# Two feed-forward blocks around attention, then gated recurrence and window pooling

A Trainium2 kernel in Tile, and a series of changes to it. Each change is traced through the code, then its result is given.

Activations sit transposed in eight `x` tiles of 128 features by 512 tokens, and weights stream from `wst` in chunks of [128, 1024] through `load()` and `chunk()`. Each chunk that goes through `chunk()` is split into a rounded part `hi` and a remainder `lo`, both F32R, and `mm3` forms a product from three TensorE matmuls that accumulate in one PSUM bank. PSUM is divided into four banks of tag `mm` for the streamed products and four of tag `at` for statistics, broadcasts, transposes and attention. VectorE and ScalarE evacuate the banks and, with GpSimd, do the norms, softmax, gates, scans and pooling, with temporaries in rotating slots of tags such as `w`, `v`, `xs` and `big`. Semaphores are generated from the tracked reads and writes of each tile, and a slot passes to its next tile only when all accessors of the old one are done.

## The inputs

The reference program's inputs, by name, type and shape:

~~~text
x: float32 [1, 512, 1024]
ffn1_norm: float32 [1, 1024]
ffn1_w_gate: float32 [1, 1024, 2816]
ffn1_w_up: float32 [1, 1024, 2816]
ffn1_w_down: float32 [1, 2816, 1024]
mix_norm: float32 [1, 1024]
w_in: float32 [1, 1024, 2856]
nsa_pe_k: float32 [1, 32, 64]
nsa_w1_k: float32 [1, 2048, 128]
nsa_w2_k: float32 [1, 128, 64]
nsa_pe_v: float32 [1, 32, 64]
nsa_w1_v: float32 [1, 2048, 128]
nsa_w2_v: float32 [1, 128, 64]
gla_w_a2: float32 [1, 16, 256]
gla_b_a: float32 [1, 256]
gla_norm: float32 [1, 128]
w_out: float32 [1, 1024, 1024]
ffn2_norm: float32 [1, 1024]
ffn2_w_gate: float32 [1, 1024, 2816]
ffn2_w_up: float32 [1, 1024, 2816]
ffn2_w_down: float32 [1, 2816, 1024]
final_norm: float32 [1024]
norm_pre_g_2: float32 [1, 1024]
w_in_2: float32 [1, 1024, 9232]
conv_qk_w_2: float32 [1, 5, 2048]
conv_qk_b_2: float32 [1, 2048]
b_igate_2: float32 [1, 2, 4]
b_fgate_2: float32 [1, 2, 4]
pool_mix_w_2: float32 [1, 4, 256, 256]
pool_scale_2: float32 [1, 1024]
mlstm_norm_g_2: float32 [1, 1024]
w_proj_pool_2: float32 [1, 1024, 1024]
w_proj_mlstm_2: float32 [1, 1024, 1024]
b_merge_2: float32 [1, 2, 1024]
w_out_2: float32 [1, 1024, 1024]
norm_post_g_2: float32 [1, 1024]
~~~

## The kernel

This version passes the check below. Parts that the changes do not touch are left out, as marked.

~~~python
import math
from contextlib import ExitStack
import numpy as np
import concourse.bass as bass
import concourse.tile as tile
from concourse import mybir
from concourse._compat import with_exitstack
F32 = mybir.dt.float32
F32R = mybir.dt.float32r
I32 = mybir.dt.int32
AF = mybir.ActivationFunctionType
ALU = mybir.AluOpType
AX = mybir.AxisListType
P = 128
T = 512
D = 1024
KT = D // P
FT = 2816 // P
NT = T // P
EPS = 1e-6
NEG = -1e30
SLOPES = [2.0 ** (-(h + 1)) for h in range(8)]
POOL_W = (2, 4, 8, 16)
MM_BANKS = 4
UP = 4
FILL = (0, 2, 4, 6, 8, 10, 13, 16)
VEC = {}
_o = 0
for _n, _c in (("ffn1", 8), ("mix", 8), ("ffn2", 8), ("final", 8), ("pre2", 8),
               ("gla_norm", 1), ("gla_ba", 2), ("conv_w", 80), ("conv_b", 16), ("pool_scale", 8),
               ("mnorm", 8), ("bmerge", 16), ("gate_b", 2), ("edge", 64)):
    VEC[_n] = _o
    _o += _c
NVEC = _o
@with_exitstack
def kernel_body(
    ctx: ExitStack,
    tc: tile.TileContext,
    xT: bass.AP,
    wst: bass.AP,
# ... lines 41 to 44 left out
):
    nc = tc.nc
    pe, act, dve, pool = nc.tensor, nc.scalar, nc.vector, nc.gpsimd
    cp = ctx.enter_context(tc.tile_pool(name="cp", bufs=1))
    wp = ctx.enter_context(tc.tile_pool(name="wp", bufs=3))
    xp = ctx.enter_context(tc.tile_pool(name="xp", bufs=KT))
    tp = ctx.enter_context(tc.tile_pool(name="tp", bufs=2))
    ps = ctx.enter_context(tc.tile_pool(name="ps", bufs=8, space=bass.MemoryType.PSUM))
    def bank(name="bank", tag="at"):
        return ps.tile([P, T], F32, tag=tag, name=name, bufs=MM_BANKS if tag == "mm" else 8 - MM_BANKS)
    def wtmp(name, shape=None):
        return tp.tile(shape or [P, T], F32, tag="w", name=name, bufs=4)
    def vtmp(name, shape=None):
        return tp.tile(shape or [P, T], F32, tag="v", name=name, bufs=4)
    def xs(name, dt=F32R, shape=None):
        return xp.tile(shape or [P, T], dt, tag="xs", name=name, bufs=16)
    vs = cp.tile([P, NVEC], F32, name="vs")
    nc.scalar.dma_start(vs, vec)
    x = [xp.tile([P, T], F32, tag="x", name=f"x{d}") for d in range(KT)]
    def vcol(name, i=0, rows=P):
        c = VEC[name] + i
        return vs[:rows, c:c + 1]
    ones = cp.tile([P, 1], F32, name="ones")
    dve.memset(ones, 1.0)
    ident = cp.tile([P, P], F32, name="ident")
    dve.memset(ident, 1.0)
    pool.affine_select(ident, ident, pattern=[[1, P]], compare_op=ALU.is_equal, fill=0.0,
                       base=0, channel_multiplier=-1)
    identr = cp.tile([P, P], F32R, name="identr")
    dve.tensor_copy(identr, ident)
    state = {"n": 0}
    def load():
        raw = wp.tile([P, 1024], F32, tag="raw", name="raw", bufs=3)
        nc.sync.dma_start(raw, wst[state["n"]])
        state["n"] += 1
        return raw
    def chunk(raw=None):
        raw = raw or load()
        hi = wp.tile([P, 1024], F32R, tag="whi", name="whi")
        lo = wp.tile([P, 1024], F32R, tag="wlo", name="wlo")
        act.copy(hi, raw)
        dve.tensor_sub(lo, raw, hi.bitcast(F32))
        return hi, lo
    class Tiles:
        def __init__(self):
            self.k = 8
        def next(self):
            if self.k == 8:
                self.c = chunk()
                self.k = 0
            k = self.k
            self.k += 1
            return self.c[0][:, k * P:(k + 1) * P], self.c[1][:, k * P:(k + 1) * P]
    def mm3(out, lh, ll, rh, rl, start, stop):
        pe.matmul(out, lh, rh, start=start, stop=False)
        pe.matmul(out, lh, rl, start=False, stop=False)
        pe.matmul(out, ll, rh, start=False, stop=stop)
    def gemm_t(tl, ah, al, name="g"):
        o = bank(name, "mm")
        n = len(ah)
        for k in range(n):
            wh, wl = tl.next()
            mm3(o, wh, wl, ah[k], al[k], k == 0, k == n - 1)
        return o
    def gemm_nat(ah, al, evac):
        c = [chunk(), chunk()]
        for i0 in range(0, NT, 2):
            outs = [bank(f"gn{i0 + i}", "mm") for i in range(2)]
            for k in range(KT):
                hi, lo = c[k // 4]
                cs = slice((k % 4) * 256, (k % 4 + 1) * 256)
                for i in range(2):
                    s = slice((i0 + i) * P, (i0 + i + 1) * P)
                    mm3(outs[i][:, :256], ah[k][:, s], al[k][:, s], hi[:, cs], lo[:, cs],
                        k == 0, k == KT - 1)
            for i in range(2):
                evac(i0 + i, outs[i][:, :256])
    def split(src, g, name, alloc):
        h, l = alloc(name + "h", F32R), alloc(name + "l", F32R)
        split_into(h, l, src, g)
        return h, l
    def split_into(h, l, src, g):
        if g is None:
            act.copy(h, src)
            dve.tensor_sub(l, src, h.bitcast(F32))
        else:
            act.activation(h, src, AF.Copy, scale=g)
            dve.scalar_tensor_tensor(l, src, g, h.bitcast(F32), op0=ALU.mult, op1=ALU.subtract)
    def sq_acc(acc, src, first):
        if first:
            act.activation(acc, src, AF.Square)
        else:
            s = wtmp("sq")
            act.activation(s, src, AF.Square)
            dve.tensor_add(acc, acc, s)
    def sums(acc):
        o = bank("st")
        for i in range(NT):
            pe.matmul(o[:, i:i + 1], acc[:, i * P:(i + 1) * P], ones, start=True, stop=True)
        return o[:, :NT]
    def rsqrt_small(src, scale, name, shape=None):
        sh = shape or [P, NT]
        v = tp.tile(sh, F32, tag=name + "v", name=name + "v")
        dve.tensor_scalar(v, src, scale, EPS, op0=ALU.mult, op1=ALU.add)
        r = tp.tile(sh, F32, tag=name, name=name)
        q = tp.tile(sh, F32, tag=name + "q", name=name + "q")
        dve.tensor_single_scalar(r.bitcast(I32), v.bitcast(I32), 1, op=ALU.logical_shift_right)
        dve.tensor_scalar(r.bitcast(I32), r.bitcast(I32), -1.0, 1597463007.0, op0=ALU.mult, op1=ALU.add)
        for _ in range(3):
            dve.tensor_mul(q, r, r)
            dve.scalar_tensor_tensor(q, q, -0.5, v, op0=ALU.mult, op1=ALU.mult)
            dve.scalar_tensor_tensor(r, q, 1.5, r, op0=ALU.add, op1=ALU.mult)
        return r
    def row_bcast(r, name="rbc"):
        o = bank("bc")
        for i in range(NT):
            pe.matmul(o[:, i * P:(i + 1) * P], r[:, i:i + 1].to_broadcast([P, P]), ident,
                      start=True, stop=True)
        b = tp.tile([P, T], F32, tag=name, name=name)
        act.copy(b, o)
        return b
    def new_acc():
        return tp.tile([P, T], F32, tag="acc", name="acc", bufs=2)
    def ffn(ah, al, stats, evac, first=None):
        with tc.tile_pool(name="hp", bufs=2 * FT) as hp:
            hd = lambda name, dt: hp.tile([P, T], dt, tag="hd", name=name)
            tl = Tiles()
            hh, hl = [], []
            rbc = None
            for f in range(FT):
                if first and f == 0:
                    g, u = first
                else:
                    g = gemm_t(tl, ah, al, "g")
                    u = gemm_t(tl, ah, al, "u")
                if rbc is None:
                    rbc = row_bcast(rsqrt_small(sums(stats()), 1.0 / D, "r"))
                t = wtmp("ft")
                dve.tensor_mul(t, g, rbc)
# ... lines 184 to 190 left out
            for d in range(KT):
                o = gemm_t(tl, hh, hl, "dn")
                dve.scalar_tensor_tensor(x[d], o, 0.5, x[d], op0=ALU.mult, op1=ALU.add)
                evac(d)
    def normed(gname, acc):
        ah, al = [], []
        def evac(d):
            a, b = split(x[d], vcol(gname, d), "x", xs)
            ah.append(a)
            al.append(b)
            sq_acc(acc, x[d], d == 0)
        return ah, al, evac
# ... lines 203 to 223 left out
    zero = cp.tile([P, 1], F32, name="zero")
    dve.tensor_scalar_mul(zero, al[KT - 1][:, :1].bitcast(F32), 0.0)
    def stats1():
        acc = new_acc()
        for d in range(KT):
            s = wtmp("sq") if d else acc
            act.activation(s, x[d], AF.Square, bias=zero)
            if d:
                dve.tensor_add(acc, acc, s)
        return acc
# ... lines 234 to 237 left out
    with ExitStack() as mx:
        mp = mx.enter_context(tc.tile_pool(name="mp", bufs=1))
        mw = mx.enter_context(tc.tile_pool(name="mw", bufs=2))
        def mt(name, dt=F32, shape=None):
            return mp.tile(shape or [P, T], dt, name=name)
# ... lines 243 to 247 left out
        valid = mt("valid", shape=[P, 1])
        pool.memset(valid, 1.0)
        pool.affine_select(valid, valid, pattern=[[0, 1]], compare_op=ALU.is_ge, fill=0.0,
                           base=-31, channel_multiplier=1)
        oo = lambda name: mp.tile([P, 4, T], F32R, tag="oo", name=name, bufs=2)
        ogl = [oo("ogh"), oo("ogl")]
        qa, kc1, kc2 = [], [], []
        qtile = lambda name: mp.tile([P, 2, T], F32R, tag="qa", name=name, bufs=4)
        vn = [mt(f"vn{i}", shape=[P, 2, 2, 66]) for i in range(NT)]
        gts = mt("gts", shape=[P, NT, 8, 3])
        kc = lambda name: mp.tile([P, T], F32, tag="kc", name=name, bufs=2)
        kcv = {n: kc(n + "cT") for n in ("k", "v")}
        r = rsqrt_small(sums(acc), 1.0 / D, "r")
        rbc = row_bcast(r)
        tl = Tiles()
        hid = {}
        cc = mt("cc", F32R, [P, 2, 2, 32])
        vcmp = []
        def compress_blocks(n):
            pe_n = pe_k if n == "k" else pe_v
            blk = [wtmp("blk", [P, 8, 2, 31]) for _ in range(2)]
            for g in range(2):
                st = new_acc()
                src = kcv[n][g * 64:(g + 1) * 64]
                nc.gpsimd.dma_start(st[0:64, :], src)
                nc.gpsimd.dma_start(st[64:128, 0:T - 1], src[:, 1:T])
                for a in range(2):
                    sv = st[:, 16 * a:16 * a + 496].rearrange("p (n j two) -> p two j n", j=8, two=2)[:, 0]
                    dve.tensor_add(blk[a][:, :, g], sv,
                                   pe_n[:, 8 * a:8 * a + 8, None].to_broadcast([P, 8, 31]))
            return blk
        def compress(n, blk):
# ... lines 280 to 285 left out
            hd = mt(f"hid{n}", shape=[P, 2, 1 if n == "k" else 4, 32])
            pool.memset(hd, 0.0)
            act.activation(hd[:, :, 0, :31], o[:, :62].rearrange("p (g n) -> p g n", g=2), AF.Gelu_apprx_tanh)
            if n == "v":
                for q in range(1, 4):
                    pool.tensor_copy(hd[:, :, q, :31], hd[:, :, 0, :31])
            return hd
        def compress_out():
            o = bank("kc")
            pe.matmul(o[:, :64], w2k, hid["k"][:, :, 0], start=True, stop=True)
            split_into(cc[:, :, 0], cc[:, :, 1], o[:, :64].rearrange("p (g n) -> p g n", g=2), None)
            vc = kc("vcmp").rearrange("p (g a s) -> p g a s", g=2, a=4)
            pool.memset(vc, 0.0)
            for g in range(2):
                vcmp.append(vc[:, g])
                o = bank("vc")
                pe.matmul(o[:, :64], hid["v"][:, g].rearrange("p a b -> p (a b)"), w2v, start=True, stop=True)
                for j in range(4):
                    rs = slice(32 * j, 32 * j + 32)
                    act.copy(vcmp[g][rs, j], o[rs, :64])
        with tc.tile_pool(name="gp", bufs=1) as gp:
            def gt(name, shape=None):
                return gp.tile(shape or [P, T], F32, name=name)
            def ga(name, tag="ga", shape=None):
                return gp.tile(shape or [P, T], F32, tag=tag, name=name, bufs=12 if tag == "ga" else 4)
            one64, one128 = ga("one64", "gb"), ga("one128", "gb")
            for o_, st_ in ((one64, 64), (one128, P)):
                pool.memset(o_, 1.0)
                pool.memset(o_[:, 0:T:st_], 0.0)
            gat = ga("gat", shape=[64, T])
            raw = load().rearrange("p (k c) -> p k c", k=KT)
            w = wp.tile([P, 1024], F32R, tag="whi", name="whi").rearrange("p (k c) -> p k c", k=KT)
            act.copy(w[:, :, :64], raw[:, :, :64])
            dve.tensor_sub(w[:, :, 64:], raw[:, :, :64], w[:, :, :64].bitcast(F32))
            o = bank("gat", "mm")
            for k in range(KT):
# ... lines 322 to 386 left out
            S = gt("S", [P, 2, P])
# ... lines 388 to 480 left out
            def vevac(i, o):
                act.activation(vn[i][:, :, :, :64], o.rearrange("p (b g s) -> p b g s", b=2, g=2), AF.Copy,
                               scale=r[:, i:i + 1])
                pool.memset(vn[i][:, :, :, 64:66], 1.0)
# ... lines 485 to 494 left out
        with tc.tile_pool(name="np", bufs=1) as np_:
            dist = np_.tile([P, T], F32, name="dist")
            pool.iota(dist, pattern=[[1, T]], base=-(T - P), channel_multiplier=-1,
                      allow_small_or_imprecise_dtypes=True)
            pool.affine_select(dist, dist, pattern=[[-1, T]], compare_op=ALU.is_ge, fill=NEG,
                               base=T - P, channel_multiplier=1)
            cdist = np_.tile([P, NT, 32], F32, name="cdist")
            pool.iota(cdist, pattern=[[0, NT], [16, 32]], base=0, channel_multiplier=0,
                      allow_small_or_imprecise_dtypes=True)
            dve.tensor_scalar_add(cdist, cdist, 15.5)
            pool.affine_select(cdist, cdist, pattern=[[P, NT], [-16, 32]], compare_op=ALU.is_ge,
                               fill=NEG, base=-31, channel_multiplier=1)
            slope = np_.tile([P, 8], F32, name="slope")
            for h in range(8):
                pool.memset(slope[:, h:h + 1], SLOPES[h])
            on = np_.tile([P, NT, 8, 64], F32, name="on")
            pool.memset(on, 0.0)
            def gla_out(d):
                o = gemm_t(tl, [ogl[0][:, c] for c in range(4)], [ogl[1][:, c] for c in range(4)], "wo")
                dve.tensor_add(x[d], o, x[d])
            GRP = ((3,), (2, 0), (1,))
            OFF = {3: 0, 2: 512, 0: 896, 1: 1024}
            def probs(b, h):
                j, e = h % 4, h // 4
                pm = np_.tile([P, 1280], F32, tag="pm", name="pm", bufs=2)
                mq = mw.tile([P, NT], F32, tag="mq", name="mq", bufs=3)
                for grp in GRP:
                    s = bank("s")
                    for i in grp:
                        n = (i + 1) * P
                        tk = slice(i * P, (i + 1) * P)
                        o = s[:, OFF[i] - OFF[grp[0]]:][:, :n]
                        pe.matmul(o, qa[j][:, e, tk], kc1[b][:, e, :n], start=True, stop=False)
                        pe.matmul(o, qa[j][:, e, tk], kc2[b][:, e, :n], start=False, stop=True)
                        dve.tensor_tensor_reduce(pm[:, OFF[i]:OFF[i] + n], o, dist[:, T - n:], 1.0, -3.0e38,
                                                 ALU.add, ALU.max, mq[:, i:i + 1])
                dve.tensor_scalar_mul(mq, mq, -SLOPES[h])
                for grp in GRP:
                    for i in grp:
                        t = pm[:, OFF[i]:OFF[i] + (i + 1) * P]
                        act.activation(t, t, AF.Exp, scale=SLOPES[h], bias=mq[:, i:i + 1])
                return pm
            def probs_t(pm):
                pt = np_.tile([P, 1280], F32, tag="pt", name="pt", bufs=2)
                for g, grp in enumerate(GRP):
                    o = bank("pT")
                    o0 = OFF[grp[0]]
                    n = sum(i + 1 for i in grp) * P
                    for k in range(n // P):
                        pe.transpose(o[:, k * P:(k + 1) * P], pm[:, o0 + k * P:o0 + (k + 1) * P], ident)
                    (dve.tensor_copy if g == 1 else act.copy)(pt[:, o0:o0 + n], o[:, :n])
                return pt
            def values(b, h, pt):
# ... lines 548 to 555 left out
                cf = mw.tile([P, NT, 1], F32, tag="cf", name="cf")
                dve.reciprocal(cf, o3[:, :, 64:65])
                dve.tensor_mul(cf, cf, gts[:, :, h, b + 1:b + 2])
                t = vtmp("pvt", [P, NT, 64])
                dve.tensor_mul(t, o3[:, :, :64], cf.to_broadcast([P, NT, 64]))
                pool.tensor_add(on[:, :, h], on[:, :, h], t)
            def compressed(i):
                tk = slice(i * P, (i + 1) * P)
                o = bank("cs")
                for h in range(8):
                    j, e = h % 4, h // 4
                    pe.matmul(o[:, h * 64:(h + 1) * 64], qa[j][:, e, tk], cc[:, e].rearrange("p a n -> p (a n)"),
                              start=True, stop=True)
                o4 = o.rearrange("p (h a n) -> p h a n", h=8, a=2)
                sc = np_.tile([P, 8, 32], F32, tag="sc", name="sc", bufs=2)
                dve.tensor_add(sc, o4[:, :, 1], cdist[:, i:i + 1].to_broadcast([P, 8, 32]))
                dve.tensor_add(sc, sc, o4[:, :, 0])
                m8 = mw.tile([P, 8], F32, tag="m8", name="m8")
                dve.reduce_max(m8, sc, axis=AX.X)
                dve.tensor_sub(sc, sc, m8[:, :, None].to_broadcast([P, 8, 32]))
                dve.tensor_mul(sc, sc, slope[:, :, None].to_broadcast([P, 8, 32]))
                act.activation(sc, sc, AF.Exp)
                l8 = mw.tile([P, 8], F32, tag="l8", name="l8")
                dve.reduce_sum(l8, sc, axis=AX.X)
# ... lines 580 to 584 left out
            def compressed_t(sc):
                o = bank("pTc")
                for e in range(2):
                    pe.transpose(o[:, e * P:(e + 1) * P], sc[:, 4 * e:4 * e + 4].rearrange("p a b -> p (a b)"),
                                 ident)
                pt = np_.tile([P, 2, P], F32, tag="ptc", name="ptc", bufs=2)
                act.copy(pt, o[:, :256].rearrange("p (e s) -> p e s", e=2))
                return pt
            def compressed_v(i, pt, l8):
                o = bank("pvc")
                for e in range(2):
                    pe.matmul(o[:, e * 256:(e + 1) * 256], pt[:, e], vcmp[e].rearrange("p a b -> p (a b)"),
                              start=True, stop=True)
                pc = vtmp("pc", [P, 8, 64])
                dve.tensor_mul(pc, o.rearrange("p (h s) -> p h s", h=8), l8[:, :, None].to_broadcast([P, 8, 64]))
                pool.tensor_add(on[:, i], on[:, i], pc)
            no = {}
            def transposed(c):
                o = bank("onT")
                for i in range(NT):
                    pe.transpose(o[:, i * P:(i + 1) * P], on[:, i, 2 * c:2 * c + 2].rearrange("p h s -> p (h s)"), ident)
                no[c] = qtile("no")
                split_into(no[c][:, 0], no[c][:, 1], o, None)
# ... lines 608 to 639 left out
    gain = cp.tile([P, KT], F32, name="gain")
    dve.tensor_mul(gain, vs[:, VEC["final"]:VEC["final"] + KT], vs[:, VEC["pre2"]:VEC["pre2"] + KT])
    def evac3(d):
        a, b = split(x[d], gain[:, d:d + 1], "x", xs)
        nh.append(a)
        nl.append(b)
        sq_acc(acc3, x[d], d == 0)
        act.activation(x[d], x[d], AF.Copy, scale=vcol("final", d))
        sq_acc(acc2, x[d], d == 0)
    ffn(ah, al, lambda: acc, evac3)
    ah, al, acc = nh, nl, acc3
    mb = ctx.enter_context(tc.tile_pool(name="mb", bufs=1))
    mv = ctx.enter_context(tc.tile_pool(name="mv", bufs=2))
    r3 = rsqrt_small(sums(acc), 1.0 / D, "r3")
    ss2 = mb.tile([P, NT], F32, name="ss2")
    dve.tensor_mul(ss2, sums(acc2), r3)
    dve.tensor_mul(ss2, ss2, r3)
    rr = rsqrt_small(ss2, 1.0 / D, "rr")
    dve.tensor_mul(rr, rr, r3)
    rbc = row_bcast(rr)
    r3bc = row_bcast(r3)
    for d in range(KT):
        pool.tensor_mul(x[d], x[d], r3bc)
    bp_ = ctx.enter_context(tc.tile_pool(name="b1", bufs=18))
    big = lambda name, dt=F32, shape=None: bp_.tile(shape or [P, T], dt, tag="big", name=name)
    lx = ExitStack()
    lp = lx.enter_context(tc.tile_pool(name="lp", bufs=1))
    lt = lambda name, dt=F32, shape=None: lp.tile(shape or [P, T], dt, name=name)
    R = 36
    tl = Tiles()
    o = gemm_t(tl, ah, al, "gates")
    gi = big("gi", shape=[R, T])
    dve.tensor_mul(gi, o[:R], rbc[:R])
    gf = wtmp("gf", [R, T])
    dve.tensor_mul(gf, o[64:64 + R], rbc[64:64 + R])
    bi, bf = vcol("gate_b", 0, R), vcol("gate_b", 1, R)
    lf = wtmp("lf", [R, T])
    act.activation(lf, gf, AF.Abs, bias=bf)
    act.activation(lf, lf, AF.Exp, scale=-1.0)
    act.activation(lf, lf, AF.Ln, bias=ones[:R])
    dve.tensor_scalar(gf, gf, bf, 0.0, op0=ALU.add, op1=ALU.min)
    dve.tensor_sub(lf, gf, lf)
    zer = lt("zer", shape=[R, 1])
    pool.memset(zer, 0.0)
    onesr, zer = ones[:R].to_broadcast([R, T]), zer.to_broadcast([R, T])
    F = big("F", shape=[R, T])
    dve.tensor_tensor_scan(F[:32], onesr[:32], lf[:32], 0.0, op0=ALU.mult, op1=ALU.add)
    dve.tensor_tensor_scan(F[32:R, ::-1], onesr[32:R], lf[32:R, ::-1], 0.0, op0=ALU.mult, op1=ALU.add)
    G = gi
    dve.scalar_tensor_tensor(G, gi, bi, F, op0=ALU.add, op1=ALU.subtract)
    M = lt("M", F32R, [R, T])
    dve.tensor_tensor_scan(M[:32], zer[:32], G[:32], -3.0e38, op0=ALU.add, op1=ALU.max)
    dve.tensor_tensor_scan(M[32:R, ::-1], zer[32:R], G[32:R, ::-1], -3.0e38, op0=ALU.add, op1=ALU.max)
    dve.tensor_add(F, F, M.bitcast(F32))
    act.activation(F, F, AF.Exp, scale=-1.0)
    Gn = mb.tile([P, NT, R], F32, name="Gn")
    En = mb.tile([P, NT, R], F32, name="En")
    for src, dst in ((G, Gn), (F, En)):
        o = bank("gT")
        for i in range(NT):
            pe.transpose(o[:, i * R:(i + 1) * R], src[:, i * P:(i + 1) * P], ident[:R, :R])
        dve.tensor_copy(dst, o[:, :NT * R].rearrange("p (i c) -> p i c", i=NT))
    def values2():
        V = [[lp.tile([P, 2, 258], F32R, tag="V", name="V", bufs=2 * NT) for _ in range(2)] for i in range(NT)]
        for e in range(2):
            def vevac2(i, o):
                vh, vl = V[i][0][:, e], V[i][1][:, e]
                act.activation(vh[:, :256], o, AF.Copy, scale=rr[:, i:i + 1])
                dve.scalar_tensor_tensor(vl[:, :256], o, rr[:, i:i + 1], vh[:, :256].bitcast(F32),
                                         op0=ALU.mult, op1=ALU.subtract)
                pool.memset(vh[:, 256:258].bitcast(F32), 1.0)
                pool.memset(vl[:, 256:258].bitcast(F32), 0.0)
            gemm_nat(ah, al, vevac2)
        return V
    def conv(c):
        o = gemm_t(tl, ah, al, "qk")
        xp_ = wtmp("cpad", [P, T + 4])
        pool.memset(xp_[:, 0:2], 0.0)
        pool.memset(xp_[:, T + 2:T + 4], 0.0)
        dve.tensor_mul(xp_[:, 2:T + 2], o, rbc)
        a = wtmp("cacc")
        act.activation(a, xp_[:, 0:T], AF.Identity, scale=vcol("conv_w", c), bias=vcol("conv_b", c))
        for j in range(1, 5):
            dve.scalar_tensor_tensor(a, xp_[:, j:j + T], vcol("conv_w", 16 * j + c), a,
                                     op0=ALU.mult, op1=ALU.add)
        act.activation(a, a, AF.Silu)
        return split(a, None, "qk", big)
    hb = [lt(f"hb{i}", shape=[P, 2, 256]) for i in range(8)]
    hss = mb.tile([P, NT, 4], F32, name="hss")
    for h in range(4):
        if h == 0:
            V = values2()
        q = [conv(2 * h + c) for c in range(2)]
        k = [conv(8 + 2 * h + c) for c in range(2)]
        if h == 2:
            V = values2()
        Mb = []
        for dr in range(2):
            o = bank("Mb")
            rw = 32 * dr + h
            pe.matmul(o, identr[:R, rw:rw + 1].to_broadcast([R, P]), M, start=True, stop=True)
            Mb.append(o)
        PK = [[lp.tile([P, T], F32R, tag="PK", name="PK", bufs=10) for _ in range(2)] for _ in range(5)]
        for j in range(NT):
            s = bank("sT")
            jk = slice(j * P, (j + 1) * P)
            for c in range(2):
                mm3(s, k[c][0][:, jk], k[c][1][:, jk], q[c][0], q[c][1], c == 0, c == 1)
            for dr in range(2):
                a, b = (j * P, T) if dr == 0 else (0, (j + 1) * P)
                dt_ = vtmp("dt")
                act.activation(dt_[:, a:b], Mb[dr][:, a:b], AF.Exp, scale=-1.0,
                               bias=Gn[:, j, 32 * dr + h:32 * dr + h + 1])
                sg = 1 if dr == 0 else -1
                pool.affine_select(dt_[:, jk], dt_[:, jk], pattern=[[sg, P]], compare_op=ALU.is_ge,
                                   fill=0.0, base=0, channel_multiplier=-sg)
                dve.scalar_tensor_tensor(dt_[:, a:b], s[:, a:b], 1.0 / 16, dt_[:, a:b],
                                         op0=ALU.mult, op1=ALU.mult)
                split_into(PK[j + dr][0][:, a:b], PK[j + dr][1][:, a:b], dt_[:, a:b], None)
        for t in range(NT):
# ... lines 760 to 765 left out
                    mm3(o[:, :258], PK[j + dr][0][:, tk], PK[j + dr][1][:, tk], V[j][0][:, h % 2], V[j][1][:, h % 2],
                        j == js[0], j == js[-1])
                ob.append(o)
            dn = mv.tile([P, 2], F32, tag="dn", name="dn")
            for dr in range(2):
                dve.scalar_tensor_tensor(dn[:, dr:dr + 1], ob[dr][:, 256:257], -1.0, En[:, t, 32 * dr + h:32 * dr + h + 1],
                                         op0=ALU.mult, op1=ALU.max)
                dve.tensor_max(dn[:, dr:dr + 1], dn[:, dr:dr + 1], ob[dr][:, 256:257])
            dve.reciprocal(dn, dn)
            hv = hb[2 * t + h // 2][:, h % 2]
            ta = mv.tile([P, 256], F32, tag="ha", name="ha")
            act.activation(ta, ob[0][:, :256], AF.Copy, scale=dn[:, 0:1])
            dve.scalar_tensor_tensor(hv, ob[1][:, :256], dn[:, 1:2], ta, op0=ALU.mult, op1=ALU.add)
            sq = mv.tile([P, 256], F32, tag="hsq", name="hsq")
            act.activation(sq, hv, AF.Square, accum_out=hss[:, t, h:h + 1])
    gate = []
    for c in range(KT):
        o = gemm_t(tl, ah, al, "zb")
        g = big("gate")
        dve.tensor_mul(g, o, rbc)
        act.activation(g, g, AF.Silu)
        gate.append(g)
    for c in range(KT):
        o = gemm_t(tl, ah, al, "o")
        t = wtmp("og")
        dve.tensor_mul(t, o, rbc)
        act.activation(t, t, AF.Sigmoid)
        dve.tensor_mul(gate[c], gate[c], t)
    hrs = rsqrt_small(hss.rearrange("p i h -> p (i h)"), 1.0 / 256, "hrs", [P, NT * 4])
    for i in range(8):
        k0 = (i // 2) * 4 + (i % 2) * 2
        dve.tensor_mul(hb[i], hb[i], hrs[:, k0:k0 + 2, None].to_broadcast([P, 2, 256]))
    yh, yl = [], []
    for c in range(KT):
        o = bank("hT")
        for t in range(NT):
            pe.transpose(o[:, t * P:(t + 1) * P],
                         hb[2 * t + c // 4][:, (c // 2) % 2, (c % 2) * P:(c % 2 + 1) * P], ident)
        dve.scalar_tensor_tensor(gate[c], o, vcol("mnorm", c), gate[c], op0=ALU.mult, op1=ALU.mult)
        a, b = split(gate[c], None, "yb", big)
        yh.append(a)
        yl.append(b)
    lx.close()
    np2 = ctx.enter_context(tc.tile_pool(name="n2", bufs=26))
    nn = lambda name, dt=F32, shape=None: np2.tile(shape or [P, T], dt, tag="n", name=name)
    def merged(yh, yl, br, into):
        for c in range(KT):
            o = gemm_t(tl, ah, al, "mg")
            t = wtmp("mgt")
            dve.tensor_mul(t, o, rbc)
            act.activation(t, t, AF.Sigmoid, bias=vcol("bmerge", 8 * br + c))
            o = gemm_t(tl, yh, yl, "pr")
            into(c, t, o)
    mm = []
    def into_b(c, t, o):
        m = nn("mm")
        dve.tensor_mul(m, t, o)
        mm.append(m)
    merged(yh, yl, 1, into_b)
    yh, yl = [], []
    for g in range(4):
# ... lines 827 to 829 left out
        for c in (2 * g, 2 * g + 1):
            o = gemm_t(tl, ah, al, "ua")
            u = wtmp("upad", [P, T + 32])
            pool.memset(u[:, 0:16], 0.0)
            pool.memset(u[:, T + 16:T + 32], 0.0)
            dve.tensor_mul(u[:, 16:T + 16], o, rbc)
            src, a, n = u, 16 - w // 2, T + w
            step = 1
            while step < w:
                n -= step
                nx = wtmp("win", [P, T + 32])
                (dve if c % 2 else pool).tensor_add(nx[:, :n], src[:, a:a + n], src[:, a + step:a + step + n])
                src, a = nx, 0
                step *= 2
            pd = vtmp("pd")
            dve.scalar_tensor_tensor(pd, src[:, a:a + T], 1.0 / w, u[:, 16:T + 16],
                                     op0=ALU.mult, op1=ALU.subtract)
            eg = mv.tile([P, 16], F32, tag="eg", name="eg")
            for e0, k0 in ((0, 0), (T - w // 2, 8)):
                n = w // 2
                ev = VEC["edge"] + 16 * g + k0
                dve.tensor_mul(eg[:, k0:k0 + n], src[:, a + e0:a + e0 + n], vs[:, ev:ev + n])
                dve.tensor_sub(pd[:, e0:e0 + n], eg[:, k0:k0 + n], u[:, 16 + e0:16 + e0 + n])
            a, b = split(pd, None, "pl", nn)
# ... lines 854 to 861 left out
        for c in range(4 if g % 2 else 0):
            k0 = c // 2 * 2
            o = gemm_t(tl, ph[k0:k0 + 2], pl[k0:k0 + 2], "mix")
            dve.scalar_tensor_tensor(za[c], o, vcol("pool_scale", 2 * g - 2 + c), za[c], op0=ALU.mult, op1=ALU.mult)
            a, b = split(za[c], None, "ya", big)
            yh.append(a)
# ... lines 868 to 870 left out
    def into_a(c, t, o):
        dve.tensor_mul(t, t, o)
        dve.tensor_add(mm[c], mm[c], t)
        a, b = split(mm[c], None, "mg", nn)
        nh.append(a)
        nl.append(b)
        i, g = c // 2, c % 2
        o = bank("xn")
        for k in range(4):
            pe.transpose(o[:, k * P:(k + 1) * P], x[4 * g + k][:, i * P:(i + 1) * P], ident)
        xn[i][g] = nn("xn")
        act.copy(xn[i][g], o)
    merged(yh, yl, 0, into_a)
    gp2 = []
    for g in range(2):
        t = nn("post2")
        nc.scalar.dma_start(t, post2[:, g * T:(g + 1) * T].to_broadcast([P, T]))
        gp2.append(t)
    wo = []
    for c in range(KT):
        raw = load()
        if c < 3:
            hi = wp.tile([P, 1024], F32R, tag="whi", name="whi")
            lo = wp.tile([P, 1024], F32R, tag="wlo", name="wlo")
        for a in range(2):
            as_ = slice(a * T, (a + 1) * T)
            if c < 3:
                h, l = hi[:, as_], lo[:, as_]
            else:
                alloc = xs if c < 7 else big
                h, l = alloc("woh", F32R), alloc("wol", F32R)
            split_into(h, l, raw[:, as_], None)
            wo.append((h, l))
    ssq = mb.tile([P, NT, 2], F32, name="ssq")
    def project(tiles, g):
        outs = [bank("wo2", "mm") for _ in tiles]
        for k in range(KT):
            for i, o in zip(tiles, outs):
                tk = slice(i * P, (i + 1) * P)
                mm3(o, nh[k][:, tk], nl[k][:, tk], *wo[g * KT + k], k == 0, k == KT - 1)
        for i, o in zip(tiles, outs):
            sq = vtmp("sq")
            act.activation(sq, o, AF.Square, accum_out=ssq[:, i, g:g + 1])
            og[i, g] = wtmp("og")
            dve.tensor_mul(og[i, g], o, gp2[g])
    def write(i):
        st = mv.tile([P, 1], F32, tag="ssi", name="ssi")
        dve.tensor_add(st, ssq[:, i, 0:1], ssq[:, i, 1:2])
        r = rsqrt_small(st, 1.0 / D, "ro", [P, 1])
        for g in range(2):
            dve.scalar_tensor_tensor(xn[i][g], og[i, g], r, xn[i][g], op0=ALU.mult, op1=ALU.add)
            nc.sync.dma_start(out[:, i, g * T:(g + 1) * T], xn[i][g])
    og = {}
# ... lines 924 to 931 left out
_OUTS = [((P, NT, D), "float32")]
def _stream(i):
    out = []
    def t_tiles(w):
        K, M = w.shape
        return w.reshape(K // P, P, M // P, P).transpose(2, 0, 1, 3).reshape(-1, P, P)
    def put(tiles):
        n = tiles.shape[0]
        assert n % 8 == 0
        out.append(tiles.reshape(n // 8, 8, P, P).transpose(0, 2, 1, 3).reshape(n // 8, P, 1024))
    def nat(w):
        K, C = w.shape
        a = w.reshape(K // 512, 4, P, C // 256, 256).transpose(3, 0, 2, 1, 4)
        out.append(a.reshape(-1, P, 1024))
    def ffn(g, u, d):
        a = np.stack([t_tiles(g).reshape(FT, KT, P, P), t_tiles(u).reshape(FT, KT, P, P)], 1)
        put(a.reshape(-1, P, P))
        put(t_tiles(d))
    def pad(parts, width):
        z = np.zeros((parts[0][1].shape[0], width), np.float32)
        for o, w in parts:
            z[:, o:o + w.shape[1]] = w
        return z
# ... lines 955 to 987 left out
    def zip_tiles(a, b):
        put(np.stack([t_tiles(a).reshape(KT, KT, P, P), t_tiles(b).reshape(KT, KT, P, P)], 1).reshape(-1, P, P))
# ... lines 990 to 1004 left out
    def put(name, a):
        vec[:a.shape[0], VEC[name]:VEC[name] + a.shape[1]] = a
# ... lines 1007 to 1035 left out
def kernel(**inputs):
# ... lines 1037 to 1041 left out
    for n, a in enumerate(_pack(inputs)):
        arrays[f"in_{n}_dram"] = a
        args.append(nc.dram_tensor(f"in_{n}_dram", a.shape, mybir.dt.from_np(a.dtype),
                                   kind="ExternalInput").ap())
    args.append(nc.dram_tensor("out_0_dram", (P, NT, D), F32, kind="ExternalOutput").ap())
# ... lines 1047 to 1052 left out
~~~

## The check

Each version is built for the chip and then run in the instruction-level simulator with its race detector on. The run must end, and the outputs must be finite and agree with the reference within bounds. A version can fail by a data race (a PSUM bank conflict among them), a semaphore race, a deadlock, NaN or inf, wrong values, a read of memory that it has not written, or a refusal by the build. The simulator fills memory that was never written with NaN and refuses most reads of bytes that still belong to an earlier tile. Tile gives a tile its slot at its first write; tiles of one tag take their slots in the order in which the code first writes them, while other ready work may be reordered; a deadlock over slots is found when the kernel is built.

## Change 1, to the kernel above

This one passes the check and is taken as given; a later change starts from it.

~~~diff
--- before.py
+++ after.py
@@ -74,7 +74,7 @@
     dve.tensor_copy(identr, ident)
     state = {"n": 0}
     def load():
-        raw = wp.tile([P, 1024], F32, tag="raw", name="raw", bufs=3)
+        raw = wp.tile([P, 1024], F32, tag="raw", name="raw")
         nc.sync.dma_start(raw, wst[state["n"]])
         state["n"] += 1
         return raw
~~~

## Change 2, to the kernel above

~~~diff
--- before.py
+++ after.py
@@ -158,8 +158,7 @@
     def row_bcast(r, name="rbc"):
         o = bank("bc")
         for i in range(NT):
-            pe.matmul(o[:, i * P:(i + 1) * P], r[:, i:i + 1].to_broadcast([P, P]), ident,
-                      start=True, stop=True)
+            pe.transpose(o[:, i * P:(i + 1) * P], r[:, i:i + 1].to_broadcast([P, P]), ident)
         b = tp.tile([P, T], F32, tag=name, name=name)
         act.copy(b, o)
         return b
~~~

The change makes `row_bcast` fill its bank with four `pe.transpose` calls on the broadcast column of `r` in place of four matmuls against `ident`. Two things are to be checked: whether `pe.transpose` of the zero-step `[P, P]` view of `r` puts the same values in `o` as the matmul did, and whether each of the four writes leaves the other column blocks of that bank intact.

In the old line `r[:, i:i + 1].to_broadcast([P, P])` is the stationary operand, so entry (m, n) of a block is the sum over k of `r[k, i]` times `ident[k, n]`, which is `r[n, i]`. A transpose of the same view puts its entry (n, m) at (m, n). The zero step makes all columns of the view equal, so that entry is again `r[n, i]`, for each of the 128 partitions m. `r` and `o` are both F32, and a transpose writes its input's dtype uncast.

Block i covers columns `i * P` to `(i + 1) * P`. Four blocks of 128 fp32 fill 512 columns, one 2 KiB bank, without overlap. The Trainium skill, "PSUM — Partial Sum Buffer", states that `first_mm` clears written-bits and not data, and that four 128×128 transposes may share a bank because nothing accumulates. `row_bcast` sends no accumulating matmul to `o`. Only `act.copy(b, o)` follows, and its dependency on all four writes holds it until the bank is complete.

Verdict: it passes the check.

Result: the version passed the check.

## Change 3, on top of change 1

~~~diff
--- before.py
+++ after.py
@@ -83,7 +83,8 @@
         hi = wp.tile([P, 1024], F32R, tag="whi", name="whi")
         lo = wp.tile([P, 1024], F32R, tag="wlo", name="wlo")
         act.copy(hi, raw)
-        dve.tensor_sub(lo, raw, hi.bitcast(F32))
+        act.activation(lo, raw, AF.Copy, scale=-1.0)
+        nc.gpsimd.dma_start(lo, raw, accum_op=ALU.add)
         return hi, lo
     class Tiles:
         def __init__(self):
~~~

The change has `chunk` build `lo` from a negated copy of `raw` on the scalar engine and an accumulating gpsimd DMA of `raw`, in place of one vector subtraction. Two things are to be checked: whether the copy in `lo` is rounded to exactly minus `hi`, so that the sum is the remainder, and whether the DMA into `lo` is ordered after that copy and before the matmuls in `mm3`.

`act.copy(hi, raw)` and `act.activation(lo, raw, AF.Copy, scale=-1.0)` run on one engine, read the same `raw` and both write F32R. The factor -1.0 changes only the sign, exactly, before the value is narrowed. A conversion that rounds to nearest or truncates takes opposite inputs to opposite results, so `lo` first holds minus `hi`. Adding `raw` gives `raw` minus `hi`, the remainder that `dve.tensor_sub` formed.

The Trainium skill, "DMA: Bandwidth & Descriptors", ties both accumulation and a cast to float32r to the GpSimd queue, where `nc.gpsimd.dma_start` issues; it adds that only the full count of 16 means that the data has landed. The DMA reads and writes `lo`, so it waits for the scalar write before it is issued. `mm3` reads the same tile as `ll`, or as `rl` in `gemm_nat`, so its matmuls wait for the DMA's full count. Each element of `lo` is named once, so no addition is lost. The DMA is also a reader of `raw`, next to two scalar reads; all three end before that tile's slot, one of three, is refilled.

Verdict: it passes the check.

Result: the version passed the check.

## Change 4, on top of change 2

~~~diff
--- before.py
+++ after.py
@@ -656,9 +656,6 @@
     rr = rsqrt_small(ss2, 1.0 / D, "rr")
     dve.tensor_mul(rr, rr, r3)
     rbc = row_bcast(rr)
-    r3bc = row_bcast(r3)
-    for d in range(KT):
-        pool.tensor_mul(x[d], x[d], r3bc)
     bp_ = ctx.enter_context(tc.tile_pool(name="b1", bufs=18))
     big = lambda name, dt=F32, shape=None: bp_.tile(shape or [P, T], dt, tag="big", name=name)
     lx = ExitStack()
@@ -673,32 +670,38 @@
     dve.tensor_mul(gf, o[64:64 + R], rbc[64:64 + R])
     bi, bf = vcol("gate_b", 0, R), vcol("gate_b", 1, R)
     lf = wtmp("lf", [R, T])
-    act.activation(lf, gf, AF.Abs, bias=bf)
-    act.activation(lf, lf, AF.Exp, scale=-1.0)
-    act.activation(lf, lf, AF.Ln, bias=ones[:R])
-    dve.tensor_scalar(gf, gf, bf, 0.0, op0=ALU.add, op1=ALU.min)
-    dve.tensor_sub(lf, gf, lf)
     zer = lt("zer", shape=[R, 1])
     pool.memset(zer, 0.0)
     onesr, zer = ones[:R].to_broadcast([R, T]), zer.to_broadcast([R, T])
     F = big("F", shape=[R, T])
-    dve.tensor_tensor_scan(F[:32], onesr[:32], lf[:32], 0.0, op0=ALU.mult, op1=ALU.add)
-    dve.tensor_tensor_scan(F[32:R, ::-1], onesr[32:R], lf[32:R, ::-1], 0.0, op0=ALU.mult, op1=ALU.add)
     G = gi
-    dve.scalar_tensor_tensor(G, gi, bi, F, op0=ALU.add, op1=ALU.subtract)
     M = lt("M", F32R, [R, T])
-    dve.tensor_tensor_scan(M[:32], zer[:32], G[:32], -3.0e38, op0=ALU.add, op1=ALU.max)
-    dve.tensor_tensor_scan(M[32:R, ::-1], zer[32:R], G[32:R, ::-1], -3.0e38, op0=ALU.add, op1=ALU.max)
-    dve.tensor_add(F, F, M.bitcast(F32))
-    act.activation(F, F, AF.Exp, scale=-1.0)
     Gn = mb.tile([P, NT, R], F32, name="Gn")
     En = mb.tile([P, NT, R], F32, name="En")
-    for src, dst in ((G, Gn), (F, En)):
-        o = bank("gT")
-        for i in range(NT):
-            pe.transpose(o[:, i * R:(i + 1) * R], src[:, i * P:(i + 1) * P], ident[:R, :R])
-        dve.tensor_copy(dst, o[:, :NT * R].rearrange("p (i c) -> p i c", i=NT))
-    def values2():
+    def gate_steps():
+        act.activation(lf, gf, AF.Abs, bias=bf)
+        act.activation(lf, lf, AF.Exp, scale=-1.0)
+        act.activation(lf, lf, AF.Ln, bias=ones[:R])
+        dve.tensor_scalar(gf, gf, bf, 0.0, op0=ALU.add, op1=ALU.min)
+        dve.tensor_sub(lf, gf, lf)
+        yield
+        dve.tensor_tensor_scan(F[:32], onesr[:32], lf[:32], 0.0, op0=ALU.mult, op1=ALU.add)
+        dve.tensor_tensor_scan(F[32:R, ::-1], onesr[32:R], lf[32:R, ::-1], 0.0, op0=ALU.mult, op1=ALU.add)
+        yield
+        dve.scalar_tensor_tensor(G, gi, bi, F, op0=ALU.add, op1=ALU.subtract)
+        dve.tensor_tensor_scan(M[:32], zer[:32], G[:32], -3.0e38, op0=ALU.add, op1=ALU.max)
+        dve.tensor_tensor_scan(M[32:R, ::-1], zer[32:R], G[32:R, ::-1], -3.0e38, op0=ALU.add, op1=ALU.max)
+        yield
+        dve.tensor_add(F, F, M.bitcast(F32))
+        act.activation(F, F, AF.Exp, scale=-1.0)
+        yield
+    def gates_t():
+        for src, dst in ((G, Gn), (F, En)):
+            o = bank("gT")
+            for i in range(NT):
+                pe.transpose(o[:, i * R:(i + 1) * R], src[:, i * P:(i + 1) * P], ident[:R, :R])
+            dve.tensor_copy(dst, o[:, :NT * R].rearrange("p (i c) -> p i c", i=NT))
+    def values2(steps=iter(())):
         V = [[lp.tile([P, 2, 258], F32R, tag="V", name="V", bufs=2 * NT) for _ in range(2)] for i in range(NT)]
         for e in range(2):
             def vevac2(i, o):
@@ -708,6 +711,8 @@
                                          op0=ALU.mult, op1=ALU.subtract)
                 pool.memset(vh[:, 256:258].bitcast(F32), 1.0)
                 pool.memset(vl[:, 256:258].bitcast(F32), 0.0)
+                if i % 2:
+                    next(steps, None)
             gemm_nat(ah, al, vevac2)
         return V
     def conv(c):
@@ -727,11 +732,13 @@
     hss = mb.tile([P, NT, 4], F32, name="hss")
     for h in range(4):
         if h == 0:
-            V = values2()
+            V = values2(gate_steps())
         q = [conv(2 * h + c) for c in range(2)]
         k = [conv(8 + 2 * h + c) for c in range(2)]
         if h == 2:
             V = values2()
+        if h == 0:
+            gates_t()
         Mb = []
         for dr in range(2):
             o = bank("Mb")
@@ -777,6 +784,9 @@
             dve.scalar_tensor_tensor(hv, ob[1][:, :256], dn[:, 1:2], ta, op0=ALU.mult, op1=ALU.add)
             sq = mv.tile([P, 256], F32, tag="hsq", name="hsq")
             act.activation(sq, hv, AF.Square, accum_out=hss[:, t, h:h + 1])
+    r3bc = row_bcast(r3)
+    for d in range(KT):
+        pool.tensor_mul(x[d], x[d], r3bc)
     gate = []
     for c in range(KT):
         o = gemm_t(tl, ah, al, "zb")
~~~

The change spreads the gate computation over the evacuations of the first `values2`, puts its transposes after the first convolutions, and moves the `r3bc` scaling of `x` behind the head loop. Two things are to be checked: whether all four steps of `gate_steps` are issued before `conv` needs the `w` slots of `lf` and `gf`, and whether `r3` and `x` stay unchanged until the moved scaling, ahead of `into_a`.

`gemm_nat` calls `evac` for i = 0 to 3, and `values2` runs it for `e` = 0 and 1. `next(steps, None)` fires at i = 1 and 3, so four times, and `gate_steps` has four `yield` lines: its whole body is issued inside `V = values2(gate_steps())`. Tag `w` has 4 slots. `gf` and `lf` are first written before `conv` takes `cpad` and `cacc`, for `values2` and `gemm_nat` call no `wtmp`. `lf` is last read by the scans of step two, so both slots come free. `gates_t()` then precedes the matmuls on `M` and the uses of `Gn` and `En`; until it runs, `gi`, `F` and eight `qk` tiles hold 10 of 18 `big` slots.

`r3` is finished in `rsqrt_small` under its own tag `r3`, and `row_bcast(r3)` only reads it. `rbc` and `r3bc` take the two slots that `tp` gives their tag. The head loop works from `ah`, `al` and the gate tiles and leaves its results in `hb` and `hss`. `pool.tensor_mul(x[d], x[d], r3bc)` follows it, once per `d`, and the transposes of `x` in `into_a` wait for that write.

Verdict: it passes the check.

Result: the version passed the check.
